# A change to a kernel

A Trainium2 kernel in raw Bass. Each change is traced through the code before it is run; then its result is given, and at the end why.

## The inputs

From the reference program:

~~~python
D_MODEL = 1024
BATCH = 1
SEQ = 256
DEPTH = 2
DEC_BATCH = 1
DEC_SEQ = 256
PAST_LEN = 128
GRID_W = 64
Q_BLOCK = 128
HEAD_DIM = 64
EPS = 1e-6
A_HEADS = 8
A_KV_HEADS = 2
A_GROUP = A_HEADS // A_KV_HEADS
A_WIDTH = A_HEADS * HEAD_DIM
A_KV_WIDTH = A_KV_HEADS * HEAD_DIM
ROT_FREQS = HEAD_DIM // 4
ROPE_THETA = 10000.0
B_HEADS = 4
B_V_DIM = 2 * HEAD_DIM
B_QK_WIDTH = B_HEADS * 2 * HEAD_DIM
B_WIDTH = B_HEADS * B_V_DIM
N_BRANCHES = 2
IN_COLS = A_WIDTH + 2 * A_KV_WIDTH + 2 * B_QK_WIDTH + B_WIDTH + N_BRANCHES * D_MODEL
REL_BUCKETS = 32
REL_MAX_DIST = 128
N_EXPERTS = 16
N_GROUPS = 4
EXPERTS_PER_GROUP = N_EXPERTS // N_GROUPS
TOP_K = 2
D_FF_EXPERT = 512
kernel_name = 'hybrid_gqa_diffattn_grouped_moe_encoder'
_drawn_inputs = setup_inputs
def setup_inputs(seed: int = 0) -> dict:
    key = jax.random.key(seed)
    ks = jax.random.split(key, 32)
    f32 = jnp.float32
    def nrm(k, shape, scale):
        return jax.random.normal(k, shape, f32) * scale
    return {
        'x_prompt': nrm(ks[0], (BATCH, SEQ, D_MODEL), 1.0),
        'x_sample': nrm(ks[1], (DEC_BATCH, DEC_SEQ, D_MODEL), 1.0),
        'c_prompt': nrm(ks[2], (BATCH, D_MODEL), 1.0),
        'c_sample': nrm(ks[3], (DEC_BATCH, D_MODEL), 1.0),
        'w_ada': nrm(ks[4], (DEPTH, D_MODEL, 6 * D_MODEL), 0.5 * D_MODEL ** -0.5),
        'b_ada': nrm(ks[5], (DEPTH, 6 * D_MODEL), 0.02),
        'norm_attn': 1.0 + nrm(ks[6], (DEPTH, D_MODEL), 0.02),
        'norm_ffn': 1.0 + nrm(ks[7], (DEPTH, D_MODEL), 0.02),
        'w_in': nrm(ks[8], (DEPTH, D_MODEL, IN_COLS), D_MODEL ** -0.5),
        'q_norm_a': 1.0 + nrm(ks[9], (DEPTH, HEAD_DIM), 0.02),
        'k_norm_a': 1.0 + nrm(ks[10], (DEPTH, HEAD_DIM), 0.02),
        'lambda_q1': nrm(ks[11], (DEPTH, HEAD_DIM), 0.1),
        'lambda_k1': nrm(ks[12], (DEPTH, HEAD_DIM), 0.1),
        'lambda_q2': nrm(ks[13], (DEPTH, HEAD_DIM), 0.1),
        'lambda_k2': nrm(ks[14], (DEPTH, HEAD_DIM), 0.1),
        'subln_b': 1.0 + nrm(ks[15], (DEPTH, B_V_DIM), 0.02),
        'rel_bias': nrm(ks[16], (REL_BUCKETS, B_HEADS), 0.5),
        'w_branch_a': nrm(ks[17], (DEPTH, A_WIDTH, D_MODEL), A_WIDTH ** -0.5),
        'w_branch_b': nrm(ks[18], (DEPTH, B_WIDTH, D_MODEL), B_WIDTH ** -0.5),
        'w_out': nrm(ks[19], (DEPTH, D_MODEL, D_MODEL), D_MODEL ** -0.5),
        'w_router': nrm(ks[20], (D_MODEL, N_EXPERTS), D_MODEL ** -0.5),
        'router_bias': nrm(ks[21], (N_EXPERTS,), 0.01),
        'w_gate': nrm(ks[22], (DEPTH, N_EXPERTS, D_MODEL, D_FF_EXPERT), D_MODEL ** -0.5),
        'w_up': nrm(ks[23], (DEPTH, N_EXPERTS, D_MODEL, D_FF_EXPERT), D_MODEL ** -0.5),
        'w_down': nrm(ks[24], (DEPTH, N_EXPERTS, D_FF_EXPERT, D_MODEL), D_FF_EXPERT ** -0.5),
        'final_norm': 1.0 + nrm(ks[25], (D_MODEL,), 0.02),
    }
def setup_inputs(seed=0):
    import zlib
    import numpy as np
    out = dict(_drawn_inputs(seed))
    spreads = {}
    factors = {'norm_attn': 3.598,
     'q_norm_a': 8.0,
     'k_norm_a': 5.418,
     'lambda_q1': 3.363,
     'lambda_k1': 3.605,
     'lambda_q2': 3.302,
     'lambda_k2': 3.561,
     'subln_b': 3.761,
     'final_norm': 2.797}
    for name, (base, spread) in spreads.items():
        noise = np.random.default_rng([zlib.crc32(name.encode()), seed]).standard_normal(out[name].shape)
        drawn = base * np.exp(spread * noise) if base else spread * noise
        out[name] = __import__('jax').numpy.asarray(drawn.astype(out[name].dtype))
    for name, factor in factors.items():
        out[name] = (out[name] * factor).astype(out[name].dtype)
    return out
~~~

## The kernel

This version passes the check below. Parts that the changes do not touch are left out, as marked.

~~~python
import math
from contextlib import ExitStack
import numpy as np
import concourse.bass as bass
from concourse import mybir
F32 = mybir.dt.float32
F32R = mybir.dt.float32r
I32 = mybir.dt.int32
ALU = mybir.AluOpType
ACT = mybir.ActivationFunctionType
AX = mybir.AxisListType.X
P = 128
D = 1024
KC = D // P
SEQ = 256
GROUPS = 2
TOK = SEQ * GROUPS
TT = TOK // P
# ... lines 19 to 26 left out
NE = 16
# ... lines 28 to 33 left out
MC = MODS * KC
# ... lines 35 to 51 left out
ADA_FIRST = 2 * KC // 4
ADA_ROUND = 4
# ... lines 54 to 169 left out
    for half in range(2):
# ... lines 171 to 204 left out
        bank = ring[k % len(ring)]
# ... lines 206 to 216 left out
def layer_uses(layer):
# ... lines 218 to 244 left out
    steps = list(merge_steps())
    for what, i in merge_order():
        gate, y, j = steps[i]
        if what == "turn_b":
# ... lines 249 to 260 stand in the diff
    yield "ranks", (1,)
    yield "map", (7,)
X_BANKS = ((6, 7), (2, 3), (0, 1), (4, 5))
def final_uses():
    for g in range(GROUPS):
        for half in range(2):
            yield ("gate_row", g, half), (0, 1, 4, 5)
# ... lines 268 to 274 stand in the diff
    layer_count = layer_uses_of[DEPTH - 1][1]
    final_use, _ = psum_uses(final_uses())
    final_use = {k: (b, n + layer_count[b]) for k, (b, n) in final_use.items()}
    ctx = ExitStack()
    with ctx:
        def sb(name, shape, dt=F32):
            return ctx.enter_context(nc.sbuf_tensor(name, shape, dt))
        def sem(name):
            return ctx.enter_context(nc.semaphore(name))
        h2_dram = nc.dram_tensor("rows_by_token", (TOK, D), F32, kind="Internal").ap()
        y_dram = nc.dram_tensor("y_by_choice", (2 * TOK, D), F32, kind="Internal").ap()
        rel_dram = nc.dram_tensor("bias_by_distance", (P, B_HEADS, 512), F32, kind="Internal").ap()
        with ExitStack() as under:
            ring = [under.enter_context(nc.sbuf_tensor(f"ring{s}", [P, 4096], F32)) for s in range(RING)]
            hT = under.enter_context(nc.sbuf_tensor("hT", [P, KC, TOK], F32))
        w_lo = [sb(f"w_lo{s}", [P, 4096], F32R) for s in range(4)]
        w_hi = sb("w_hi", [P, W_BUFS, KC, P], F32R)
        x_hi = sb("x_hi", [P, KC, TOK], F32R)
        x_lo = sb("x_lo", [P, KC, TOK], F32R)
        xT = sb("xT", [P, KC, TOK])
        bias = sb("bias", [P, B_HEADS, 2, SEQ])
# ... lines 296 to 302 left out
        def part(at, n):
            return z[:, at:at + n]
# ... lines 305 to 339 left out
        x_diag = part(11264, TOK).rearrange("p (t n) -> p t n", t=TT)
        x_rms = part(11776, 2 * TT).rearrange("p (i t) -> p i t", i=2)
        gate_rows = ring[1][:, 0:GROUPS * D].rearrange("p (g d) -> p g d", g=GROUPS)
        norm_row = ring[1][:, GROUPS * D:(GROUPS + 1) * D]
        gate_diag = ring[2][:, 0:GROUPS * D].rearrange("p (g c n) -> p g c n", g=GROUPS, c=KC)
        x_squares = ring[2][:, GROUPS * D:(GROUPS + 1) * D]
        with ExitStack() as under:
            tmp = under.enter_context(nc.sbuf_tensor("tmp", [P, 2, TOK], F32))
        br_hi = sb("br_hi", [P, 2, 4, P], F32R)
        root = sb("root", [P, 2, TOK])
        squares = root[:, :, SEQ:TOK]
        silu = tmp
        act_rows = root[:, 0, :]
        rstd = sb("rstd", [P, TOK])
        ka_turned = rstd
        params = sb("params", [P, DEPTH, PAR_W])
        cur = sb("cur", [P, PAR_W])
        cg = part(10248, GROUPS * KC).rearrange("p (g k) -> p g k", g=GROUPS)
        cs = sb("cs", [P, KC, 32 + GROUPS * (ADA_ROUND - 1)])
        cs_at = GROUPS * (ADA_ROUND - 1)
        mod = sb("mod", [P, MC, GROUPS])
# ... lines 361 to 366 stand in the diff
        nmax = sb("nmax", [P, 3, 2, 2])
        psums = sb("psums", [P, 3, 2, 2])
# ... lines 369 to 372 left out
        sc = part(10240, 64).rearrange("p (t e) -> p t e", t=TT)
        biased = part(10304, 64).rearrange("p (t e) -> p t e", t=TT)
# ... lines 375 to 381 stand in the diff
        beats = part(11392, 512).rearrange("p (i q a b) -> p i q a b", i=2, a=EPG, b=EPG)
        picked = part(11904, (TT + 1) * NE)
        rank = part(11984, (TT + 1) * NE)
# ... lines 385 to 390 stand in the diff
        reached = part(9216, 200).rearrange("p (m i) -> p m i", m=2 * TT)
        in_tile = part(9416, 192).rearrange("p (m i) -> p m i", m=2 * TT)
# ... lines 393 to 406 left out
        bank = [ctx.enter_context(nc.psum_tensor(f"bank{b}", [P, 512], F32)) for b in range(8)]
        def K(name, rows=P):
            at, n = CONST_COLS[name]
            return const[0:rows, at:at + n]
# ... lines 411 to 417 stand in the diff
            names += [f"nmax_{slot}", f"exp_{slot}", f"prob_{slot}", f"pT_{slot}"]
        S = {n: sem(n) for n in names}
        full = [sem(f"full{b}") for b in range(8)]
        free = [sem(f"free{b}") for b in range(8)]
        layer_sems = list(S.values()) + full + free
# ... lines 423 to 453 left out
        in_pool = sem("in_pool")
# ... lines 455 to 478 left out
        class Own:
            def __init__(self, eng, handle):
                self.eng, self.handle, self.n = eng, handle, 0
            def step(self, ins):
                ins.then_inc(self.handle, 1)
                self.n += 1
            def last(self):
                self.eng.wait_ge(self.handle, self.n)
            def upto(self, n):
                self.eng.wait_ge(self.handle, n)
        def wait_full(eng, use, key):
            b, n = use[key]
            eng.wait_ge(full[b], n + 1)
            return bank[b]
        def freed(ins, use, key):
            ins.then_inc(free[use[key][0]], 1)
        def pairs_of(eng):
            eng.wait_ge(S["plan_ready"], 1)
            before = eng.value_load(plan_i[0:1, 0:1], min_val=0, max_val=(DEPTH - 1) * MAX_TILES // 2)
            rest = eng.value_load(plan_i[0:1, 2:3], min_val=NE // 2 - 1, max_val=MAX_TILES // 2 - 1)
            return before, rest
        def pairs_until(eng, layer):
            eng.wait_ge(planned, layer + 1)
            return eng.value_load(plan_i[0:1, 1:2], min_val=0, max_val=(DEPTH - 1) * MAX_TILES // 2)
        def wait_landed(eng, layer, b):
# ... lines 504 to 506 left out
            eng.wait_ge(landed[s], layer * (16 * all_parts) + 16 * parts)
        def group_view(slot, b, c):
            n = W_IN[b][1] if b in W_IN else 512
            return slot[:, 0:KC * n].rearrange("p (k n) -> p k n", k=KC)[:, :, c * P:(c + 1) * P]
        def wait_h(eng, c):
# ... lines 512 to 518 stand in the diff
                dst = ring[SLOT[b]][:, :]
                if b.startswith("ada"):
                    src = t_in["w_ada"][layer:layer + 1, :, int(b[3:]) * 512:(int(b[3:]) + 1) * 512]\
# ... lines 522 to 609 left out
        def _(pe):
            mm = nc.tensor.matmul
            def take(use, key):
                b, n = use[key]
                if n:
                    pe.wait_ge(free[b], n)
                return bank[b]
            def done(use, key, ins):
                ins.then_inc(full[use[key][0]], 1)
            def keep_warm(out, n):
                for _ in range(n):
                    mm(out[:, 0:2 * P], K("ident"), const[:, 0:2 * P], start=True, stop=True)
# ... lines 622 to 660 left out
            def ada_rows(layer, i):
# ... lines 662 to 666 left out
                first, last = (i - nth, i - nth + ADA_ROUND - 1) if i >= ADA_FIRST else (i, i)
# ... lines 668 to 747 left out
            for layer in range(DEPTH):
# ... lines 749 to 882 left out
                for what, n in merge_order():
                    gate, y, j = steps[n]
                    if what == "turn_b":
                        ps = take(layer_use, ("turn_b", n))
                        pe.wait_ge(S["ob_ready"], n + 1)
                        for t in range(TT):
                            ins = nc.tensor.transpose(ps[:, t * P:(t + 1) * P], qbT[:, n, t * P:(t + 1) * P], K("ident"))
                        done(layer_use, ("turn_b", n), ins)
                        continue
                    if what == "gate":
# ... lines 893 to 896 left out
                        continue
                    if j == 0:
                        pe.wait_ge(S["o_lo_ready"], 4 if gate == "ga" else 8)
                    ps = take(layer_use, (y, j))
                    pe.wait_ge(S["br_lo_ready"], n + 1)
                    for k in range(4):
                        ins = mm3(ps[:, :], br_hi[:, n % 2, k, :], br_low[gate][:, k, j * P:(j + 1) * P],
                                  o_hi[gate][k], o_lo[gate][k], k == 0, k == 3)
# ... lines 905 to 942 stand in the diff
                            ins = nc.tensor.transpose(ps[:, q * P:(q + 1) * P], hT[:, 4 * half + q, t * P:(t + 1) * P],
                                                      K("ident"))
                        done(layer_use, ("rows", t, half), ins)
                def row_map():
                    ps = take(layer_use, "map")
                    pe.wait_ge(S["map_ready"], 1)
                    for m in range(2 * TT):
                        ins = mm(ps[:, 0:MAX_TILES], at_place[:, m, :], in_tile[:, m, :], start=(m == 0),
                                 stop=(m == 2 * TT - 1))
                    done(layer_use, "map", ins)
                ps = take(layer_use, "ranks")
                pe.wait_ge(S["pick_ready"], 1)
                width = (TT + 1) * NE
                mm(ps[:, 0:width], K("tri"), picked, start=True, stop=False)
                for k in range(1, TT + 1):
                    ins = mm(ps[:, k * NE:width], K("ones"), picked[:, 0:width - k * NE], start=False, stop=(k == TT))
                done(layer_use, "ranks", ins)
                pe.wait_ge(free[layer_use["mean2"][0]], layer_use["mean2"][1] + 1)
                keep_warm(bank[layer_use["mean2"][0]], 3)
# ... lines 962 to 1013 left out
                def expert(p, par, last=False):
                    n = (before + p) * 2 + par
                    ends_here = last and par == 1
                    first = 2 + 6 * par
# ... lines 1018 to 1072 left out
        def _(act):
            af = nc.scalar.activation
# ... lines 1075 to 1097 left out
            for t in range(TT):
                act.wait_ge(in_x[t], 16)
                af(x_square, got[0][:, t, :], ACT.Square, accum_out=x_rms[:, 0, t:t + 1]).then_inc(x_mean, 1)
# ... lines 1101 to 1103 left out
            af(cs[:, :, cs_at:cs_at + GROUPS].rearrange("p k g -> p g k"), cg[:, :, :], ACT.Silu).then_inc(silu_done, 1)
            af(x_rms[:, 1, :], x_rms[:, 0, :], ACT.Sqrt, bias=eps[:, 0:1], scale=1.0 / D).then_inc(x_mean, 1)
            def x_factors():
                act.wait_ge(x_rstd, 1)
                act.wait_ge(in_const, 16)
                for t in range(TT):
                    af(x_diag[:, t, :], K("ident"), ACT.Identity, scale=x_rms[:, 0, t:t + 1]).then_inc(x_diag_ready, 1)
                act.wait_ge(set_dve, 1)
                af(lam_s[0:1, 1, :, :], lam_s[0:1, 0, :, :], ACT.Exp).then_inc(set_act, 1)
# ... lines 1113 to 1120 left out
            def group_square(g, c):
# ... lines 1122 to 1124 left out
                af(hT[:, c, tok], xT[:, c, tok], ACT.Square).then_inc(S["sq_ready"], 1)
# ... lines 1126 to 1129 left out
            def norm_square(use, what, c, out):
                b, n = use[(what, c)]
                act.wait_ge(free[b], n + 1)
                af(out[:, c, :], xT[:, c, :], ACT.Square).then_inc(S["sq_ready"], 1)
            def high_part(layer, n):
# ... lines 1135 to 1140 left out
                nc.scalar.copy(w_hi[:, n % W_BUFS, :, :], group_view(ring[SLOT[b]], b, c)).then_inc(S["w_hi_ready"], 1)
            def weigh_first(layer, t):
                act.wait_ge(got_rows[t], layer * 16)
                af(got[0][:, t, :], got[0][:, t, :], ACT.Identity, scale=gw[:, 0, t:t + 1])\
                    .then_inc(S["got_weighed"], 1)
            def norm_split(layer):
                for what in SPLIT_ORDER:
                    c = int(what[1:])
                    if what[0] == "w":
                        if layer == 0:
                            high_part(layer, c)
                        continue
                    act.wait_ge(S["xn_ready"], c + 1)
                    for g in range(GROUPS):
                        tok = slice(g * SEQ, (g + 1) * SEQ)
                        h = hT[:, c, tok]
                        if c in SCALE_DVE:
                            ins = af(x_hi[:, c, tok], h, ACT.Identity, bias=mod[:, c, g:g + 1])
                        else:
                            ins = af(h, h, ACT.Identity, bias=mod[:, c, g:g + 1], scale=mul1[:, 0, c, g:g + 1])
                    if c not in SCALE_DVE:
                        ins.then_inc(S["h_ready_a"], 1)
# ... lines 1163 to 1170 stand in the diff
                        ins = af(h, h, ACT.Identity, bias=mod[:, 3 * KC + c, g:g + 1], scale=mul1[:, 1, c, g:g + 1])
                    ins.then_inc(S["h_ready_a"], 1)
            def ada_copy(i):
# ... lines 1174 to 1177 left out
                nc.scalar.copy(tmp[:, nth % 2, :], ps[:, :]).then_inc(S["ada_rows"], 1)
                act.wait_ge(S["ada_rows"], nth + 1)
                nc.scalar.sem_inc(free[layer_use[("ada_rows", i)][0]], 1)
            for layer in range(DEPTH):
# ... lines 1182 to 1187 left out
                if layer == 0:
                    for c in range(1, KC, 2):
                        ps = wait_full(act, use, ("back", c))
                        freed(nc.scalar.copy(xT[:, c, :], ps[:, :]), use, ("back", c))
# ... lines 1192 to 1227 left out
                for q in QKV_ORDER:
# ... lines 1229 to 1232 left out
                    elif q[:2] == "qa" or q == "ka":
# ... lines 1234 to 1237 left out
                        af(head_squares[:, r, :], ps[:, :], ACT.Square).then_inc(S["act_own"], 1)
                        roped += 1
                        af(dst, ps[:, :], ACT.Identity, scale=gamma).then_inc(S["act_own"], 1)
# ... lines 1241 to 1244 left out
                    elif q[:2] in ("qb", "kb"):
# ... lines 1246 to 1249 left out
                        nc.scalar.copy(dst, ps[:, :]).then_inc(S["act_own"], 1)
# ... lines 1251 to 1257 left out
                def branch_high(n):
# ... lines 1259 to 1265 left out
                    nc.scalar.copy(br_hi[:, n % 2, :, :], w[:, :, j * P:(j + 1) * P]).then_inc(S["br_hi_ready"], 1)
# ... lines 1267 to 1282 left out
                def turned_copy(k, slot):
                    name = "pT_" + ("a0", "a1", "b")[slot]
                    ps = wait_full(act, use, ("turn", k, slot))
                    nc.scalar.copy(pT[slot].rearrange("p k q -> p (k q)"), ps[:, :]).then_inc(S[name], 1)
# ... lines 1287 to 1322 left out
                for c in range(4):
                    nc.scalar.copy(o_hi["ga"][c], qaT[:, c, :]).then_inc(S["o_hi_ready"], 1)
                for n, (gate, y, j) in enumerate(steps):
# ... lines 1326 to 1329 left out
                    af(gates[:, n % 2, :], ps[:, :], ACT.Sigmoid).then_inc(S["gate_ready"], 1)
                    if 1 <= n <= 4:
                        turned = wait_full(act, use, ("turn_b", n - 1))
                        af(o_hi["gb"][n - 1], turned[:, :], ACT.Identity, scale=cur[:, PAR["subln"]:PAR["subln"] + 1])\
                            .then_inc(S["o_hi_ready"], 1)
# ... lines 1335 to 1340 left out
                for c in range(KC):
# ... lines 1342 to 1344 left out
                    nc.scalar.copy(x_hi[:, c, :], mT[:, c, :]).then_inc(S["x_hi_ready"], 1)
# ... lines 1346 to 1350 left out
                freed(af(tok_root2, ps[:, 0:TT], ACT.Sqrt, bias=eps[:, 0:1], scale=1.0 / D), use, "mean2")
                act.wait_ge(free[use["mean2"][0]], use["mean2"][1] + 1)
                nc.scalar.sem_inc(S["root_ready"], 1)
                af(warm[:, 0:1], eps[:, 0:1], ACT.Sigmoid)
                earlier = pairs_until(act, layer)
                act.wait_ge(w_landed[0][0], earlier * 16 + 16)
# ... lines 1357 to 1372 stand in the diff
                        nc.scalar.copy(rows_tok[:, t, half * 512:(half + 1) * 512], ps[:, :])\
# ... lines 1374 to 1380 stand in the diff
                        .then_inc(part_hi_ready, 1)
                before = earlier
                def high(k, p, par, h, buf, at):
# ... lines 1384 to 1386 left out
                    nc.scalar.copy(part_hi[buf], ring[EXPERT_SLOTS[par][k]][:, h * 2048:(h + 1) * 2048])\
                        .then_inc(part_hi_ready, 1)
                def rows_high(n, par):
                    act.wait_ge(xgT_done, n + 1)
                    for half in range(2):
                        ins = nc.scalar.copy(xg_hi[:, par, 4 * half:4 * half + 4, :].rearrange("p c n -> p (c n)"),
                                             bank[4 + half][:, :])
                    ins.then_inc(xg_hi_ready, 1)
                def places(p, par):
                    first = 2 + 6 * par
                    return (before + p) * 2 + par, (before + p) * 12 + first, [(first + 2 + i) % 4 for i in range(9)]
                def expert_begin(p, par, last=False):
# ... lines 1399 to 1403 left out
                    af(silu[:, par, :], bank[0][:, :], ACT.Silu).then_inc(silu_ready, 1)
# ... lines 1405 to 1409 left out
                def expert_end(p, par, last=False):
# ... lines 1411 to 1413 left out
                    nc.scalar.copy(aT_hi.rearrange("p f n -> p (f n)"), bank[6][:, :]).then_inc(aT_hi_ready, 1)
# ... lines 1415 to 1475 left out
        def _(dve):
# ... lines 1477 to 1486 left out
            def bias_table():
                dve.wait_ge(in_rel, 16 * 2)
                v.tensor_copy(relb_wide[0:BUCKETS, :, :],
                              relb[0:BUCKETS, :].unsqueeze(2).to_broadcast([BUCKETS, B_HEADS, P])).then_inc(set_bias, 1)
            def lam_products():
# ... lines 1492 to 1495 left out
                v.tensor_reduce(lam_s[0:1, 0, :, :], lam_pr[0:1, :, :, :], AX, ALU.add).then_inc(set_dve, 1)
# ... lines 1497 to 1526 left out
            def add_square(own, before, c):
# ... lines 1528 to 1530 left out
                first = mT[:, 0, :] if c == 1 else tmp[:, 0, :]
# ... lines 1532 to 1543 left out
            def norm_scale(c):
                if c not in SCALE_DVE:
                    v.tensor_tensor(hT[:, c, :], xT[:, c, :], rstd[:, :], ALU.mult).then_inc(S["xn_ready"], 1)
                    return
                for g in range(GROUPS):
                    tok = slice(g * SEQ, (g + 1) * SEQ)
                    ins = v.scalar_tensor_tensor(hT[:, c, tok], xT[:, c, tok], mul1[:, 0, c, g:g + 1], rstd[:, tok],
                                                 ALU.mult, ALU.mult)
                ins.then_inc(S["xn_ready"], 1)
            def norm_low(c):
                dve.wait_ge(S["x_hi_ready"], c + 1)
                if c not in SCALE_DVE:
                    v.tensor_tensor(x_lo[:, c, :], hT[:, c, :], x_hi[:, c, :].bitcast(F32), ALU.subtract)\
                        .then_inc(S["x_lo_ready"], 1)
                    return
                for g in range(GROUPS):
                    tok = slice(g * SEQ, (g + 1) * SEQ)
                    ins = v.scalar_tensor_tensor(x_lo[:, c, tok], hT[:, c, tok], mod[:, c, g:g + 1],
# ... lines 1562 to 1579 stand in the diff
                for n in range(ADA_ROUND if i >= ADA_FIRST else 1):
                    own.step(v.tensor_reduce(mod[:, 4 * (i + n):4 * (i + n) + 4, :],
                                             parts[:, :, n * GROUPS:(n + 1) * GROUPS, :], AX, ALU.add))
                own.last()
                v.sem_inc(free[layer_use[("ada_cols", i)][0]], 1)
            def ada_finish(own, which, m0, m1):
                bada = cur[:, PAR["b_ada"] + m0:PAR["b_ada"] + m1]
                own.step(v.tensor_tensor(mod[:, m0:m1, :], mod[:, m0:m1, :],
                                         bada.unsqueeze(2).to_broadcast([P, m1 - m0, GROUPS]), ALU.add))
# ... lines 1589 to 1591 left out
                own.step(v.scalar_tensor_tensor(mul1[:, which, :, :], mod[:, sc_:sc_ + KC, :], 1.0,
                                                cur[:, at:at + KC].unsqueeze(2).to_broadcast([P, KC, GROUPS]),
                                                ALU.add, ALU.mult))
                own.last()
                v.sem_inc(S["mod_ready"], 1)
            def group_rstd(own, g):
                b, n = layer_use[("sumsq", g)]
                dve.wait_ge(free[b], n + 1)
                tok = slice(g * SEQ, (g + 1) * SEQ)
# ... lines 1601 to 1608 left out
            def mix(t):
                dve.wait_ge(S["got_weighed"], t + 1)
                v.scalar_tensor_tensor(got[0][:, t, :], got[1][:, t, :], gw[:, 1, t:t + 1], got[0][:, t, :],
                                       ALU.mult, ALU.add).then_inc(S["mix_ready"], 1)
# ... lines 1613 to 1634 left out
            for layer in range(DEPTH):
# ... lines 1636 to 1686 left out
                for q in QKV_ORDER:
                    if q.startswith("rope"):
# ... lines 1689 to 1702 left out
                        v.tensor_tensor(x, tmp[:, 0, :], rstd[:, :], ALU.mult).then_inc(S["rope_done"], 1)
# ... lines 1704 to 1776 left out
                def pair_values_out(k):
                    c, g = PAIRS[k]
                    ps = wait_full(dve, use, ("pair_values", k))
                    v.tensor_copy(qaT[:, c, g * SEQ:(g + 1) * SEQ], ps[:, 0:SEQ]).then_inc(S["oa_ready"], 1)
# ... lines 1781 to 1803 left out
                def out_low(n):
                    dve.wait_ge(S["o_hi_ready"], n + 1)
                    if n < 4:
                        v.tensor_tensor(o_lo["ga"][n], qaT[:, n, :], o_hi["ga"][n].bitcast(F32), ALU.subtract)\
                            .then_inc(S["o_lo_ready"], 1)
                        return
                    b, uses = use[("turn_b", n - 4)]
                    v.scalar_tensor_tensor(o_lo["gb"][n - 4], bank[b][:, :], cur[:, PAR["subln"]:PAR["subln"] + 1],
                                           o_hi["gb"][n - 4].bitcast(F32), ALU.mult, ALU.subtract)\
                        .then_inc(S["o_lo_ready"], 1)
                    dve.wait_ge(S["o_lo_ready"], n + 1)
                    v.sem_inc(free[b], 1)
                def rows_scale(c):
                    rows = qbT[:, c, :].rearrange("p (g t d) -> p g t d", g=GROUPS, t=2)
                    factor = ob_rms[:, 0, :].rearrange("p (g c t) -> p c g t", g=GROUPS, c=B_HEADS)[:, c, :, :]
                    v.tensor_tensor(rows, rows, factor.unsqueeze(3).to_broadcast([P, GROUPS, 2, P]), ALU.mult)\
# ... lines 1820 to 1822 left out
                dve.wait_ge(S["ob_root"], 1)
                own.step(v.reciprocal(ob_rms[:, 0, :], ob_rms[:, 1, :]))
# ... lines 1825 to 1830 stand in the diff
                        .then_inc(S["x_lo_ready"], 1)
                for n, (gate, y, j) in enumerate(steps):
# ... lines 1833 to 1846 left out
                    if y == "yb":
# ... lines 1848 to 1850 left out
                        v.tensor_tensor(mT[:, j, :], mT[:, j, :], root[:, j % 2, :], ALU.add)\
                            .then_inc(S["m_ready"], 1)
                for c in range(4, KC):
                    merged_low(c)
                for j in range(KC):
# ... lines 1856 to 1861 stand in the diff
                dve.wait_ge(S["root_ready"], 1)
                own.step(v.reciprocal(tok_rstd2, tok_root2))
                own.last()
# ... lines 1865 to 1872 stand in the diff
                def first_gate_low(h):
                    dve.wait_ge(part_hi_ready, earlier * 12 + h + 1)
# ... lines 1875 to 1881 stand in the diff
                own.step(v.tensor_tensor(biased[:, :, :], sc[:, :, :], rb[:, :].unsqueeze(1).to_broadcast([P, TT, NE]),
                                         ALU.add))
# ... lines 1884 to 1887 left out
                other, this = quad.unsqueeze(2).to_broadcast(pair), quad.unsqueeze(3).to_broadcast(pair)
                lower = K("lower").rearrange("p (a b) -> p a b", a=EPG)
# ... lines 1890 to 1932 left out
                own.step(v.tensor_tensor(over[0], over[0], over[1], ALU.add))
                own.last()
                own.step(v.tensor_reduce(sm[9], over[0].rearrange("p t a b -> p (t a) b"), AX, ALU.add))
                own.last()
                best_group = sm[9].unsqueeze(2).to_broadcast([P, TT * NG, EPG])
# ... lines 1938 to 1949 left out
                own.last()
                ps = wait_full(dve, use, "ranks")
                own.step(v.tensor_scalar(rank, ps[:, 0:(TT + 1) * NE], -float(P), None, ALU.add))
# ... lines 1953 to 1961 stand in the diff
                for k in (2, 3):
                    own.last()
                    own.step(v.scalar_tensor_tensor(sm[5], count, float((k - 1) * P), sm[5], ALU.is_gt, ALU.add))
# ... lines 1965 to 1967 left out
                for k in (1, 2, 4, 8):
                    own.last()
                    own.step(v.tensor_tensor(ends[:, 1 - a, 8:8 + NE], ends[:, a, 8:8 + NE],
                                             ends[:, a, 8 - k:8 + NE - k], ALU.add))
# ... lines 1972 to 1975 left out
                own.step(v.tensor_tensor(wide[:, 4, :, :], rank_in,
                                         K("expert_at").unsqueeze(1).to_broadcast([P, TT, NE]), ALU.add))
                own.last()
                own.step(v.scalar_tensor_tensor(sm[6], sm[6], float(P), K("later_at"), ALU.mult, ALU.add))
                own.last()
                own.step(v.scalar_tensor_tensor(wide[:, 2, :, :], rank_in, -0.5,
                                                sm[6].unsqueeze(1).to_broadcast([P, TT, NE]), ALU.is_ge, ALU.mult))
# ... lines 1983 to 2021 left out
                def expert(p, par, last=False):
                    n = (before + p) * 2 + par
                    ends_here = last and par == 1
                    first = 2 + 6 * par
# ... lines 2026 to 2112 left out
            def gated_sum(t):
# ... lines 2114 to 2117 left out
                dve.wait_ge(gate_rows_ready, 2 * GROUPS)
# ... lines 2119 to 2136 left out
        def _(pool):
            pool.wait_ge(landed[SLOT["kb"]], 32)
            pool.dma_start(const[:, HEAD_W:KEPT_W], t_in["const"][:, HEAD_W:KEPT_W]).then_inc(in_rest, 16)
            pool.dma_start(w_rout[:, :, :], t_in["w_router"].rearrange("(k p) e -> p k e", p=P)).then_inc(in_pool, 16)
            pool.dma_start(rb[:, :], t_in["router_bias"].partition_broadcast(P)).then_inc(in_pool, 16)
            for layer in range(DEPTH):
# ... lines 2143 to 2145 left out
                if layer == 0:
                    pool.wait_ge(rel_ready, 1)
                    pool.dma_start(rel_dram, rel_rows).then_inc(rel_out, 16)
                    pool.wait_ge(rel_out, 16)
                    for t in range(2):
# ... lines 2151 to 2156 stand in the diff
                def gather(par, index):
                    pool.indirect_dma_start(xg[:, par, :], None, h2_dram,
                                            bass.IndirectOffsetOnAxis(ap=index, axis=0),
                                            bounds_check=TOK - 1, oob_is_err=False).then_inc(xg_landed[par], 16)
                def scatter(par, index):
                    pool.indirect_dma_start(y_dram, bass.IndirectOffsetOnAxis(ap=index, axis=0), y_row[:, par, :],
                                            None, bounds_check=2 * TOK - 1, oob_is_err=False).then_inc(y_sent[par], 16)
# ... lines 2164 to 2177 left out
                def send(p, par):
                    index = index_of(1, p * 2 + par, par)
# ... lines 2180 to 2220 left out
~~~

## The check

Each version is built for the chip and then run in the instruction-level simulator with its race detector on. The run must end, and the outputs must be finite and agree with the reference within bounds. A version can fail by a data race, a semaphore race, a deadlock, NaN or inf, wrong values, a read of memory that it has not written, or a refusal by the build. The simulator fills memory that was never written with NaN and refuses most reads of bytes that still belong to an earlier tile.

## Change 1, to the kernel above

~~~diff
--- before.py
+++ after.py
@@ -249,12 +249,12 @@
             yield ("turn_b", i), (4, 5, 6, 7)
         else:
             yield (gate if what == "gate" else y, j), (0, 1, 2, 3)
+    yield "route_add", (1,)
     for j in range(KC):
         yield ("out", j), (4, 5, 6, 7)
+    yield "router", (0,)
     yield "mean2", (3,)
     yield "spread2", (2,)
-    yield "router", (0,)
-    yield "scores", (1,)
     for half in range(2):
         for t in range(TT):
             yield ("rows", t, half), (4, 5, 6, 7)
@@ -268,7 +268,8 @@
     for t in range(TT):
         for half in range(2):
             yield ("x_tok", t, half), (X_BANKS[t][half],)
-SHIFT_ACT = (0, 2, 4, 5, 7)
+SHIFT_ACT = (0, 1, 2, 3, 4)
+SHIFT_POOL = (5, 6, 7)
 SCALE_DVE = (0, 4)
 def build_trunk(nc, t_in, y_prompt, y_sample):
     layer_uses_of = [psum_uses(layer_uses(layer)) for layer in range(DEPTH)]
@@ -361,6 +362,9 @@
         mul1 = sb("mul1", [P, 2, KC, GROUPS])
         w_rout = sb("w_rout", [P, KC, NE])
         rb = sb("rb", [P, NE])
+        route_const = part(0, GROUPS * NE).rearrange("p (g e) -> p g e", g=GROUPS)
+        route_w = rstd[:, 0:GROUPS * KC * NE].rearrange("p (g k e) -> p g k e", g=GROUPS, k=KC)
+        route_a = rstd[:, GROUPS * KC * NE:2 * GROUPS * KC * NE].rearrange("p (g k e) -> p g k e", g=GROUPS, k=KC)
         lam_s = part(10264, 6 * DEPTH).rearrange("p (i v l) -> p i v l", i=3, v=2)
         eps = sb("eps", [P, 1])
         warm = sb("warm", [P, 1])
@@ -375,7 +379,6 @@
         small = part(10368, 160).rearrange("p (i e) -> p i e", i=10)
         wide = part(10528, 320).rearrange("p (i t e) -> p i t e", i=5, t=TT)
         pick = part(10848, 128).rearrange("p (i t e) -> p i t e", i=2, t=TT)
-        logits = part(12288, TOK)
         tok_root2 = part(12800, TT)
         tok_rstd2 = part(12808, TT)
         spread_diag = part(8192, TOK).rearrange("p (t n) -> p t n", t=TT)
@@ -385,6 +388,7 @@
         order_in = part(12064, 64)
         first_two = part(12128, 64)
         gw = sb("gw", [P, 2, TT])
+        wide_rstd = tmp[:, 1, :]
         in_first = tmp[:, 1, :].rearrange("p (t n) -> p t n", t=TT)
         slots = part(11368, 2 * TT).rearrange("p (i t) -> p i t", i=2)
         slot_place = part(11376, 4 * TT).rearrange("p (i m) -> p i m", i=2)
@@ -411,7 +415,7 @@
         names = ["mod_ready", "ada_rows", "x_hi_ready", "x_lo_ready", "w_hi_ready", "w_lo_ready",
                  "vaT_ready", "sq_ready", "sumsq_ready", "xn_ready", "h_ready_a", "h_ready_v", "qkb_ready",
                  "v_ready", "rope_in", "rope_done",                  "oa_ready", "ob_root", "got_weighed", "mix_ready", "ob_ready", "gate_ready", "m_ready", "br_hi_ready", "br_lo_ready",
-                 "o_hi_ready", "o_lo_ready", "logits_ready", "score_ready",
+                 "o_hi_ready", "o_lo_ready", "raw_ready", "score_ready", "route_ready", "spread_ready", "h_ready_p", "h_pool_own",
                  "rows_ready", "first_ready", "root_ready", "diag2_ready", "first_half", "first_hi", "first_lo", "pick_ready", "map_ready", "index_ready",
                  "act_own", "dve_own", "plan_ready"]
         for slot in ("a0", "a1", "b"):
@@ -512,7 +516,7 @@
             if c in SHIFT_ACT:
                 eng.wait_ge(S["h_ready_a"], KC - len(SCALE_DVE) + SHIFT_ACT.index(c) + 1)
             else:
-                eng.wait_ge(S["h_ready_v"], [k for k in range(KC) if k not in SHIFT_ACT].index(c) + 1)
+                eng.wait_ge(S["h_ready_p"], SHIFT_POOL.index(c) + 1)
         @block.sync
         def _(sp):
             def load(layer, b):
@@ -905,38 +909,43 @@
                     done(layer_use, (y, j), ins)
                 nc.tensor.drain().then_inc(used[SLOT["bra"]], 1)
                 nc.tensor.drain().then_inc(used[SLOT["brb"]], 1)
+                ps = take(layer_use, "route_add")
+                pe.wait_ge(S["route_ready"], 1)
+                done(layer_use, "route_add", mm(ps[:, 0:GROUPS * KC * NE], K("ones"),
+                                                route_a.rearrange("p g k e -> p (g k e)"), start=True, stop=True))
                 for j in range(KC):
                     b = f"wo{j // 4}"
                     in_group(("out", j), OUT_GROUPS + j, first=(j == 0), before=KC)
                     if j % 4 == 3:
                         nc.tensor.drain().then_inc(used[SLOT[b]], 1)
                 before = pairs_until(pe, layer)
+                raw = take(layer_use, "router")
+                def route(k):
+                    b, n = layer_use[("out", k)]
+                    pe.wait_ge(free[b], n + 1)
+                    for t in range(TT):
+                        ins = mm(raw[:, t * NE:(t + 1) * NE], xT[:, k, t * P:(t + 1) * P], route_w[:, t // 2, k, :],
+                                 start=(k == 0 and t == 0), stop=(k == KC - 1))
+                    return ins
+                route(0)
+                route(1)
                 ps = take(layer_use, "mean2")
-                keep_warm(ps, 5)
                 pe.wait_ge(S["sumsq_ready"], 1)
                 for t in range(TT):
                     ins = mm(ps[:, t:t + 1], tmp[:, 0, t * P:(t + 1) * P], K("ones")[:, 0:1], start=True, stop=True)
                 done(layer_use, "mean2", ins)
+                route(2)
+                route(3)
                 ps = take(layer_use, "spread2")
-                keep_warm(ps, 4)
                 pe.wait_ge(S["diag2_ready"], 1)
                 done(layer_use, "spread2", mm(ps[:, :], K("ones"), spread_diag.rearrange("p t n -> p (t n)"),
                                               start=True, stop=True))
-                ps = take(layer_use, "router")
-                keep_warm(ps, 3)
-                pe.wait_ge(in_pool, 16 * 2)
-                for k in range(KC):
-                    wait_h(pe, k)
-                    j = 32 * (k % 4)
-                    ins = mm(ps[j:j + NE, :], w_rout[:, k, :], hT[:, k, :], start=(k < 4), stop=(k >= KC - 4))
+                for k in range(4, KC):
+                    ins = route(k)
                 done(layer_use, "router", ins)
-                ps = take(layer_use, "scores")
-                pe.wait_ge(S["logits_ready"], 1)
-                for t in range(TT):
-                    ins = mm(ps[:, t * NE:(t + 1) * NE], logits[:, t * P:(t + 1) * P], K("by_expert"),
-                             start=True, stop=True)
-                done(layer_use, "scores", ins)
                 for half in range(2):
+                    for k in range(4 * half, 4 * half + 4):
+                        wait_h(pe, k)
                     for t in range(TT):
                         ps = take(layer_use, ("rows", t, half))
                         for q in range(4):
@@ -1163,8 +1172,8 @@
                         act.wait_ge(S["h_ready_a"], [k for k in range(KC) if k not in SCALE_DVE].index(c) + 1)
                         ins = nc.scalar.copy(x_hi[:, c, :], hT[:, c, :])
                     ins.then_inc(S["x_hi_ready"], 1)
-            def norm_shift():
-                for n, c in enumerate(SHIFT_ACT):
+            def norm_shift(first, last):
+                for n, c in list(enumerate(SHIFT_ACT))[first:last]:
                     act.wait_ge(S["xn_ready"], KC + n + 1)
                     for g in range(GROUPS):
                         h = hT[:, c, g * SEQ:(g + 1) * SEQ]
@@ -1357,16 +1366,12 @@
                 def first_gate_high(h):
                     nc.scalar.copy(gate_hi_first[h], ring[EXPERT_SLOTS[0][0]][:, h * 2048:(h + 1) * 2048])\
                         .then_inc(part_hi_ready, 1)
-                first_gate_high(0)
-                norm_shift()
-                ps = wait_full(act, use, "router")
-                nc.scalar.copy(logits, ps[:, :]).then_inc(S["logits_ready"], 1)
-                act.wait_ge(S["logits_ready"], 1)
-                nc.scalar.sem_inc(free[use["router"][0]], 1)
-                ps = wait_full(act, use, "scores")
-                af(sc[:, :, :].rearrange("p t e -> p (t e)"), ps[:, 0:TT * NE], ACT.Sigmoid).then_inc(S["score_ready"], 1)
-                act.wait_ge(S["score_ready"], 1)
-                nc.scalar.sem_inc(free[use["scores"][0]], 1)
+                ps = wait_full(act, use, "spread2")
+                nc.scalar.copy(wide_rstd, ps[:, :]).then_inc(S["spread_ready"], 1)
+                norm_shift(0, 3)
+                act.wait_ge(S["raw_ready"], 1)
+                af(sc[:, :, :], sc[:, :, :], ACT.Sigmoid).then_inc(S["score_ready"], 1)
+                norm_shift(3, len(SHIFT_ACT))
                 for half in range(2):
                     for t in range(TT):
                         ps = wait_full(act, use, ("rows", t, half))
@@ -1374,7 +1379,8 @@
                             .then_inc(S["rows_ready"], 1)
                         act.wait_ge(S["rows_ready"], TT * half + t + 1)
                         nc.scalar.sem_inc(free[use[("rows", t, half)][0]], 1)
-                first_gate_high(1)
+                for h in range(2):
+                    first_gate_high(h)
                 act.wait_ge(w_landed[0][1], earlier * 16 + 16)
                 for h in range(2):
                     nc.scalar.copy(part_hi[h], ring[EXPERT_SLOTS[0][1]][:, h * 2048:(h + 1) * 2048])\
@@ -1562,18 +1568,23 @@
                                                  x_hi[:, c, tok].bitcast(F32), ALU.add, ALU.subtract)
                 ins.then_inc(S["x_lo_ready"], 1)
             def norm_apply(own, wide_rstd):
-                for c in range(KC):
-                    ins = v.tensor_tensor(hT[:, c, :], xT[:, c, :], wide_rstd[:, :], ALU.mult)
-                    if c in SHIFT_ACT:
-                        ins.then_inc(S["xn_ready"], 1)
-                        continue
-                    own.step(ins)
-                    own.last()
-                    for g in range(GROUPS):
-                        h = hT[:, c, g * SEQ:(g + 1) * SEQ]
-                        ins = v.tensor_scalar(h, h, mul1[:, 1, c, g:g + 1], mod[:, 3 * KC + c, g:g + 1],
-                                              ALU.mult, ALU.add)
-                    ins.then_inc(S["h_ready_v"], 1)
+                for c in SHIFT_ACT:
+                    v.tensor_tensor(hT[:, c, :], xT[:, c, :], wide_rstd[:, :], ALU.mult).then_inc(S["xn_ready"], 1)
+            def route_inputs():
+                dve.wait_ge(in_pool, 16 * 2)
+                every = [P, KC, NE]
+                for g in range(GROUPS):
+                    v.tensor_tensor(route_w[:, g, :, :], w_rout[:, :, :],
+                                    mul1[:, 1, :, g].unsqueeze(2).to_broadcast(every), ALU.mult)
+                for g in range(GROUPS):
+                    ins = v.tensor_tensor(route_a[:, g, :, :], w_rout[:, :, :],
+                                          mod[:, 3 * KC:4 * KC, g].unsqueeze(2).to_broadcast(every), ALU.mult)
+                ins.then_inc(S["route_ready"], 1)
+            def route_sum(use):
+                ps = wait_full(dve, use, "route_add")
+                v.tensor_reduce(route_const[:, :, :], ps[:, 0:GROUPS * KC * NE]
+                                .rearrange("p (g k e) -> p g e k", g=GROUPS, k=KC), AX, ALU.add)\
+                    .then_inc(free[use["route_add"][0]], 1)
             def ada_sum(own, i):
                 ps = wait_full(dve, layer_use, ("ada_cols", i))
                 parts = ps[:, :].rearrange("p (q j r) -> p q r j", q=4, j=4)
@@ -1825,6 +1836,7 @@
                 own.last()
                 for c in range(B_HEADS):
                     rows_scale(c)
+                route_inputs()
                 def merged_low(c):
                     dve.wait_ge(S["x_hi_ready"], KC + c + 1)
                     v.tensor_tensor(x_lo[:, c, :], mT[:, c, :], x_hi[:, c, :].bitcast(F32), ALU.subtract)\
@@ -1856,6 +1868,8 @@
                     add_gated(use, ("out", j), j, 0)
                     if OUT_GROUPS + W_BUFS + j < len(W_GROUPS):
                         low_part(OUT_GROUPS + W_BUFS + j)
+                    if j == 0:
+                        route_sum(use)
                     if j > 0:
                         add_square(own, 2 * KC * min(layer, 1), j - 1)
                 add_square(own, 2 * KC * min(layer, 1), KC - 1)
@@ -1865,8 +1879,18 @@
                 v.tensor_tensor(spread_diag, K("ident").unsqueeze(1).to_broadcast([P, TT, P]),
                                 tok_rstd2.unsqueeze(2).to_broadcast([P, TT, P]), ALU.mult).then_inc(S["diag2_ready"], 1)
                 norm_apply(own, wait_full(dve, use, "spread2"))
-                own.last()
+                ps = wait_full(dve, use, "router")
+                rowed = [P, TT, NE]
+                dve.wait_ge(free[use["route_add"][0]], use["route_add"][1] + 1)
+                own.step(v.tensor_tensor(sc[:, :, :], ps[:, 0:TT * NE].rearrange("p (t e) -> p t e", t=TT),
+                                         tok_rstd2.unsqueeze(2).to_broadcast(rowed), ALU.mult))
+                own.last()
+                v.sem_inc(free[use["router"][0]], 1)
+                by_group = sc[:, :, :].rearrange("p (g t) e -> p g t e", g=GROUPS)
+                v.tensor_tensor(by_group, by_group, route_const[:, :, :].unsqueeze(2).to_broadcast([P, GROUPS, 2, NE]),
+                                ALU.add).then_inc(S["raw_ready"], 1)
                 dve.wait_ge(S["xn_ready"], KC + len(SHIFT_ACT))
+                dve.wait_ge(S["spread_ready"], 1)
                 v.sem_inc(free[use["spread2"][0]], 1)
                 earlier = pairs_until(dve, layer)
                 first_gate = EXPERT_SLOTS[0][0]
@@ -1875,7 +1899,6 @@
                     cols = slice(h * 2048, (h + 1) * 2048)
                     v.tensor_tensor(w_low[first_gate][:, cols], ring[first_gate][:, cols], gate_hi_first[h].bitcast(F32),
                                     ALU.subtract).then_inc(part_lo_ready, 1)
-                first_gate_low(0)
                 own.step(v.memset(picked[:, TT * NE:(TT + 1) * NE], 0.0))
                 dve.wait_ge(S["score_ready"], 1)
                 dve.wait_ge(in_pool, 16 * 2)
@@ -1953,9 +1976,11 @@
                 dve.wait_ge(S["pick_ready"], 1)
                 own.last()
                 v.sem_inc(free[use["ranks"][0]], 1)
+                dve.wait_ge(S["h_ready_p"], len(SHIFT_POOL))
                 for t in range(TT):
                     v.tensor_scalar(in_first[:, t, :], K("place"), rank[:, t * NE:t * NE + 1],
                                     picked[:, t * NE:t * NE + 1], ALU.is_equal, ALU.mult).then_inc(S["first_ready"], 1)
+                first_gate_low(0)
                 count = rank[:, TT * NE:(TT + 1) * NE]
                 rank_in = rank[:, 0:TT * NE].rearrange("p (t e) -> p t e", t=TT)
                 own.step(v.tensor_scalar(sm[5], count, 0.0, None, ALU.is_gt))
@@ -2151,6 +2176,15 @@
                         src = bass.AP(tensor=rel_dram.tensor, offset=SEQ - 1 - t * P,
                                       ap=[[B_HEADS * 512 - 1, P], [512, B_HEADS], [1, SEQ]])
                         pool.dma_start(bias[:, :, t, :], src).then_inc(rel_back, 16)
+                pool.wait_ge(S["spread_ready"], 1)
+                for c in SHIFT_POOL:
+                    nc.gpsimd.tensor_tensor(hT[:, c, :], xT[:, c, :], wide_rstd, ALU.mult).then_inc(S["h_pool_own"], 1)
+                    pool.wait_ge(S["h_pool_own"], SHIFT_POOL.index(c) + 1)
+                    for g in range(GROUPS):
+                        h = hT[:, c, g * SEQ:(g + 1) * SEQ]
+                        ins = nc.gpsimd.tensor_scalar(h, h, mul1[:, 1, c, g:g + 1], mod[:, 3 * KC + c, g:g + 1],
+                                                      ALU.mult, ALU.add)
+                    ins.then_inc(S["h_ready_p"], 1)
                 for t in range(TT):
                     pool.wait_ge(S["rows_ready"], TT + t + 1)
                     pool.dma_start(h2_dram[t * P:(t + 1) * P, :], rows_tok[:, t, :]).then_inc(h2_out, 16)
~~~

### Trace

1. The hunks, in order.
- `layer_uses`: adds "route_add" on bank 1, moves "router" (bank 0) ahead of "mean2" (bank 3) and "spread2" (bank 2), drops "scores".
- `SHIFT_ACT` becomes (0..4); `SHIFT_POOL` is (5, 6, 7).
- New views: `route_const` at z 0..31, `route_w` at `rstd` 0..255, `route_a` at `rstd` 256..511.
- `logits` is removed; `wide_rstd` aliases `tmp[:, 1, :]`, as does `in_first`.
- New semaphores: raw_ready, route_ready, spread_ready, h_ready_p, h_pool_own.
- `wait_h` uses h_ready_p for chunks 5 to 7.
- TensorE: a "route_add" matmul, `route(k)` interleaved with mean2 and spread2, `wait_h` moved to the row transposes.
- ScalarE: `norm_shift` is split, bank 2 is copied to `wide_rstd`, Sigmoid runs in place on `sc`, `first_gate_high(0)` moves later.
- VectorE: shorter `norm_apply`, new `route_inputs`, `route_sum`, logit scaling, two new waits, `first_gate_low(0)` later.
- GpSimd: normalises `hT` chunks 5 to 7.

2. Do `route_w` and `route_a` fit and get written before use? GROUPS·KC·NE = 256, so the two views fill the 512 columns of `rstd`. Four VectorE writes to disjoint ranges end in `ins.then_inc(S["route_ready"], 1)`. TensorE runs `pe.wait_ge(S["route_ready"], 1)` before the route_add matmul and so before every `route(k)`. The last earlier TensorE read of `ka_turned = rstd` lies in lines left out.

3. Bank 1. The route_add matmul writes 256 columns with `start=True, stop=True`. `route_sum` waits on `full[1]`, reduces over k and increments `free[1]`. VectorE waits `free[...] >= n + 1` before it reads `route_const`, which covers the same-engine read. "ranks" is the next user of bank 1 and its `take` waits for that same increment, so the count of uses and frees stays equal after "scores" leaves. TensorE issues route_add before ("out", 0), and VectorE calls `route_sum` after `add_gated` for j = 0, so no cycle forms.

4. The router accumulation in bank 0. Only k = 0, t = 0 has `start=True`. The Trainium skill, "PSUM — Partial Sum Buffer", states that this clears the written-bits of the whole bank on the quadrants written, and that later groups on disjoint columns find clear bits and overwrite. Columns are 0..15, 16..31, 32..47 and 48..63, on all 128 partitions. Trips t = 1, 2, 3 of k = 0 overwrite, and k = 1..7 add. The matmuls in between write banks 3 and 2, so bank 0 keeps its bits.

5. The arithmetic. The logit of a token in group g is the sum over d of (x·rstd·mul1 + shift)·W. This equals rstd times the sum of x·(mul1·W), plus the sum of shift·W. `route_w[:, t // 2, k, :]` picks group 0 for t = 0, 1 and group 1 for t = 2, 3. The ones matmul sums over partitions, the reduce over k. `tok_rstd2` is one value per token and tile. The values agree. `route(k)` waits `free[b] >= n + 1` of ("out", k), which the code of `add_gated` raises in lines left out.

6. Bank 2, "spread2". TensorE ends with `done(layer_use, "spread2", mm(...))`, one increment of `full[2]`. Before the change only VectorE read this bank, through `norm_apply(own, wait_full(dve, use, "spread2"))`. The parameter `wide_rstd` of `norm_apply` shadows the SBUF alias, so `v.tensor_tensor(hT[:, c, :], xT[:, c, :], wide_rstd[:, :], ALU.mult)` still reads bank 2, all 512 columns and 128 partitions, five times for c = 0..4.

7. The new reader of bank 2. ScalarE now runs `ps = wait_full(act, use, "spread2")` and `nc.scalar.copy(wide_rstd, ps[:, :])`. It waits for the same value of `full[2]` as VectorE. Does any line order the two readers? VectorE's `dve.wait_ge(S["spread_ready"], 1)` stands after `norm_apply` and after the router scaling, so it only guards `free[2]`. ScalarE's first wait on `xn_ready` is inside `norm_shift(0, 3)`, after the copy. ScalarE's earlier waits, `pairs_until` and `w_landed[0][0]`, do not involve these VectorE reads. Neither reader waits for the other.

8. Is a read beside a read a fault? The same page of the Trainium skill states that two engines on one bank and quadrant at once raise a collision error, ScalarE-read with VectorE-read included, and that colliding readers get wrong data. Both engines are released by one increment and both read all four quadrants of bank 2. The absence of an ordering holds on every schedule, in layer 0 already. The existing code avoids this pattern: in `out_low`, VectorE reads the "turn_b" bank only after `dve.wait_ge(S["o_hi_ready"], n + 1)`, raised by ScalarE's read. This is an unordered PSUM bank conflict.

9. The alias `tmp[:, 1, :]`. ScalarE's copy follows `full[2]`, which follows mean2, which waits sumsq_ready after VectorE's square sums. GpSimd reads it after `pool.wait_ge(S["spread_ready"], 1)`. VectorE overwrites it as `in_first` only after `dve.wait_ge(S["h_ready_p"], len(SHIFT_POOL))`. The third increment comes from an instruction that follows the wait on h_pool_own = 3, so all three reads have completed.

10. GpSimd operands are all in SBUF. For c = 5, 6, 7 the waits on h_pool_own are 1, 2, 3, and h_ready_p reaches 1, 2, 3, matching `SHIFT_POOL.index(c) + 1` in `wait_h`. Only the second `tensor_scalar` (g = 1) carries the increment; each Q7 core handles its own partitions in order. The `xT` reads follow spread_ready, downstream of the squares of all eight chunks. Whether ScalarE's squares into `hT` are used here is in lines left out.

11. Counts on ScalarE. `norm_shift` waits xn_ready ≥ 8 + n + 1, that is 9, 10, 11, then 12, 13; VectorE raises it five times to 13. `wait_h` asks h_ready_a ≥ 6 + index + 1, 7 to 11, met by five increments. raw_ready needs `full[0]`, which TensorE gives without any `wait_h`. The Sigmoid therefore does not block, and the row transposes get chunks 3 and 4 afterwards.

12. The moved `first_gate` steps. part_hi_ready is raised for h = 0, 1 after the eight row copies, in the old order, so the counts `earlier * 12 + h + 1` hold. `first_gate_low(0)` waits after "ranks". TensorE issues the rows before "ranks" and ScalarE frees them without needing anything that VectorE issues after its wait for "ranks", so no deadlock appears. What lies under `part(0, 32)` is in lines left out.

13. Weighing. The accumulation, counts and aliases close on printed lines. One fault stands: ScalarE's copy and VectorE's five products read bank 2 after the same `full[2]` increment with nothing between them, in the first layer and on every schedule. The remaining doubt is whether the race detector reports a read against a read. The forecast is a data race in the form of a PSUM bank conflict on bank 2.

Verdict before the run: it fails with a data race (chance of passing: 22 in 100).

### Result

The version failed with a data race.

~~~text
PsumBankConflict: PSUM bank conflict (core 0): Activation READ(bank2) and the earlier DVE READ(bank2) both use PSUM bank 2, partitions 0-31, and nothing orders them: the earlier instruction is DVE instruction #373 and engine Activation is only synchronized with DVE instructions through #368.
Prior Instruction I-8887 : DVE TensorTensor out=[dt.float32@hT_set+2048:[[4096, 128], [1, 512]]] in=[dt.float32@xT_set+2048:[[4096, 128], [1, 512]], dt.float32@bank2_set:[[512, 128], [1, 512]]] op=AluOpType.mult  update:S[xn_ready]++1
Current Instruction I-6682 : ACT TensorCopy wait:S[full2]>=24 out=[dt.float32@tmp_set+512:[[1024, 128], [1, 512]]] in=[dt.float32@bank2_set:[[512, 128], [1, 512]]]  update:S[spread_ready]++1
~~~

## Trying a fix

Steps 7 and 8 found this. DVE #373, writing `hT_set+2048`, is the fifth product (c = 4); the Activation copy into `tmp_set+512` is `wide_rstd`, waiting only `full2` >= 24. A repair can make VectorE's bank 2 reads follow `spread_ready`, as `out_low` follows its ScalarE reader.

~~~diff
--- before.py
+++ after.py
@@ -1879,4 +1879,5 @@
                 v.tensor_tensor(spread_diag, K("ident").unsqueeze(1).to_broadcast([P, TT, P]),
                                 tok_rstd2.unsqueeze(2).to_broadcast([P, TT, P]), ALU.mult).then_inc(S["diag2_ready"], 1)
+                dve.wait_ge(S["spread_ready"], 1)
                 norm_apply(own, wait_full(dve, use, "spread2"))
                 ps = wait_full(dve, use, "router")
@@ -1891,5 +1892,4 @@
                                 ALU.add).then_inc(S["raw_ready"], 1)
                 dve.wait_ge(S["xn_ready"], KC + len(SHIFT_ACT))
-                dve.wait_ge(S["spread_ready"], 1)
                 v.sem_inc(free[use["spread2"][0]], 1)
                 earlier = pairs_until(dve, layer)
~~~

ScalarE's copy completes before any VectorE product reads bank 2, and the moved wait still precedes the increment of `free[2]`. No count changes. The copy needs only TensorE's `full[2]` and earlier waits, while `xn_ready` is first asked after it, so no cycle forms. GpSimd reads the SBUF copy, not the bank. The remaining risk is a second fault hidden in left-out aliases, such as `part(0, 32)`, `rstd` or the moved `first_gate` buffers. Chance of passing: 77 in 100.

The patched version stopped with an error in the simulator.

~~~text
RuntimeError: I-2533: start=False matmul into bank0 outside an open accumulation group in that PSUM bank (none started, already stopped, or the data belongs to another group): missing start=True?
~~~

### A second try, on top of the first

The bank 2 conflict is gone; a second fault that it hid now shows. The message names a `start=False` matmul, I-2533, into bank0 and calls the group unstarted, stopped or foreign. Bank 0 is "router". In `route(KC - 1)`, `stop=(k == KC - 1)` is true for all four values of t. The t = 0 matmul ends the group that k = 0, t = 0 opened, and t = 1 follows with `start=False`, so I-2533 is likely that one. In "ranks" one stop on columns 64 to 79 ends the group of all 80 columns, so a stop counts for the bank. The change's `stop` expression is the fault. One group needs one start and one stop, on its first and last matmul. A start per t would clear the bits of the other partial sums.

~~~diff
--- before.py
+++ after.py
@@ -926,5 +926,5 @@
                     for t in range(TT):
                         ins = mm(raw[:, t * NE:(t + 1) * NE], xT[:, k, t * P:(t + 1) * P], route_w[:, t // 2, k, :],
-                                 start=(k == 0 and t == 0), stop=(k == KC - 1))
+                                 start=(k == 0 and t == 0), stop=(k == KC - 1 and t == TT - 1))
                     return ins
                 route(0)
~~~

All 32 matmuls now lie in one open group, whose last instruction also raises `full[0]`, so VectorE reads a closed group. The first writes of t = 1, 2, 3 find clear bits and overwrite. The chief risk is that the simulator also refuses these first writes, because the started matmul covered only columns 0 to 15, whereas that of "ranks" covers its full width. Left-out aliases of z and `rstd` remain a smaller risk. Chance of passing: 72 in 100.

The patched version passed the check.

The run confirms both edits together, in the simulator (not run on a chip). The moved `spread_ready` wait cures the bank conflict by ordering VectorE's five products after ScalarE's copy. The `stop` edit satisfies the checker's group rule, and the interleaving of `route(k)` stays; on a chip, where the stop flag has no observable effect, that edit changes nothing and only quiets the check. The first try's "`xn_ready` is first asked after it" is false: `norm_split` asks earlier, for counts 1 to 8. The second try's "a stop counts for the bank" is too broad. The router code before the change opened four groups in bank 0, one per 32-partition quadrant, and its stop at k = 4 in the first quadrant did not end the other three, whose `start=False` matmuls followed and passed the check.

## Why change 1 failed

The deciding rule is in the Trainium skill, "PSUM — Partial Sum Buffer": two engines must not access one bank and 32-partition quadrant at once, and overlapping reads bring a collision error and wrong data on a chip. Before the change VectorE was this use's only printed reader, so `full[2]` sufficed.

The second failure comes from a rule of the simulator: a `start=False` matmul, as this kernel issues them, needs an open group in its bank. The runs fit a group that is tracked per quadrant of the bank and ended by its first stop. That page says the flag has no observable effect on hardware.

The trace in hindsight. Steps 7 and 8 decided the first failure, and they hold on the missing order and on reads against reads. In step 7, "first wait on `xn_ready`" is too broad: `norm_split` waits for counts 1 to 8 of it before, but those come from `norm_scale` and cover none of the five products. The first message settles step 13's doubt: the checker reports a read against a read.

Step 13's claim that the accumulation closes on printed lines is false for the checker. Its claim that the aliases close on printed lines is false too: steps 2, 10 and 12 leave parts of them to lines left out. Step 4 traced the start flag and the written-bits rightly, but never weighed `stop=(k == KC - 1)`, which ended the group at t = 0 of the last k. The first try did not weigh it either, and its run exposed it.

Steps 2, 5, 10 and 12 rested partly on left-out lines (the last read of `ka_turned`, `add_gated`, ScalarE's squares into `hT`, what lies under `part(0, 32)`). The patched version changes none of those places and passes, so they raise no fault in the simulator; that settles nothing about the chip.

To carry over. When a change adds a reader of a PSUM bank on a second engine, list every other engine's access to the same bank and quadrants and find the wait that orders the two, reads against reads included. One `full` increment that releases both engines does not order them. A wait placed after the reads guards only the release of the bank. When several column ranges on the same quadrants share one accumulation group, check the stop flag as well as the start: for the checker it belongs on the last matmul alone.
